# A change to a kernel

A Trainium2 kernel in raw Bass. Each change is traced through the code before it is run; then its result is given, and at the end why.

## The inputs

From the reference program:

~~~python
D_MODEL = 1024
BATCH = 1
SEQ = 128
DEPTH = 2
DEC_BATCH = 1
DEC_SEQ = 128
PAST_LEN = 128
GRID_W = 64
HD = 64
A_HEADS = 8
A_KV_HEADS = 2
A_GROUP = A_HEADS // A_KV_HEADS
WINDOW = 128
BLK = 128
B_HEADS = 4
B_HD = 64
C_HEADS = 8
C_NOPE = 64
C_ROPE = 32
C_V = 64
Q_LORA = 256
KV_LORA = 128
BRANCH_A = A_HEADS * HD
BRANCH_B = B_HEADS * 2 * B_HD
BRANCH_C = C_HEADS * C_V
IN_SPLITS = (A_HEADS * HD, A_KV_HEADS * HD, A_KV_HEADS * HD,
             B_HEADS * 2 * B_HD, B_HEADS * 2 * B_HD, B_HEADS * 2 * B_HD,
             Q_LORA, KV_LORA, C_ROPE, 3 * D_MODEL)
IN_COLS = sum(IN_SPLITS)
N_EXPERTS = 64
TOP_K = 6
N_GROUPS = 8
TOPK_GROUPS = 4
F_EXPERT = 256
F_SHARED = 256
ROUTED_SCALE = 2.5
QBLK = 128
ROPE_BASE = 10000.0
EPS = 1e-6
NEG = -1e30
kernel_name = "hybrid_diffusion_prefix_trunk_step"
~~~

The reference program's inputs, by name, type and shape:

~~~text
x_prompt: float32 [1, 128, 1024]
x_sample: float32 [1, 128, 1024]
cache_swa_k: float32 [1, 2, 128, 2, 64]
cache_swa_v: float32 [1, 2, 128, 2, 64]
cache_dif_k: float32 [1, 2, 128, 4, 2, 64]
cache_dif_v: float32 [1, 2, 128, 4, 128]
cache_mla_ckv: float32 [1, 2, 128, 128]
cache_mla_kpe: float32 [1, 2, 128, 32]
c: float32 [1, 1024]
c_ctx: float32 [1024]
w_mod: float32 [2, 1024, 6144]
b_mod: float32 [2, 6144]
norm_attn_pre: float32 [2, 1024]
norm_attn_post: float32 [2, 1024]
norm_ffn_pre: float32 [2, 1024]
norm_ffn_post: float32 [2, 1024]
w_in: float32 [2, 1024, 5792]
swa_sink: float32 [2, 8]
dif_lq1: float32 [2, 64]
dif_lk1: float32 [2, 64]
dif_lq2: float32 [2, 64]
dif_lk2: float32 [2, 64]
dif_subln: float32 [2, 128]
mla_q_norm: float32 [2, 256]
mla_w_uq: float32 [2, 256, 768]
mla_kv_norm: float32 [2, 128]
mla_w_ukv: float32 [2, 128, 1024]
w_branch_a: float32 [2, 512, 1024]
w_branch_b: float32 [2, 512, 1024]
w_branch_c: float32 [2, 512, 1024]
w_out: float32 [2, 1024, 1024]
router_w: float32 [2, 1024, 64]
router_bias: float32 [2, 64]
moe_w_gate: float32 [2, 64, 1024, 256]
moe_w_up: float32 [2, 64, 1024, 256]
moe_w_down: float32 [2, 64, 256, 1024]
shared_w_gate: float32 [2, 1024, 256]
shared_w_up: float32 [2, 1024, 256]
shared_w_down: float32 [2, 256, 1024]
~~~

## The kernel

This version passes the check below. Parts that the changes do not touch are left out, as marked.

~~~python
import math
from contextlib import ExitStack
import numpy as np
import concourse.bass as bass
from concourse import mybir
from concourse.bass import ds
F32 = mybir.dt.float32
I32 = mybir.dt.int32
U32 = mybir.dt.uint32
ALU = mybir.AluOpType
ACT = mybir.ActivationFunctionType
X = mybir.AxisListType.X
P = 128
D = 1024
KC = D // P
# ... lines 16 to 20 left out
A_HEADS, A_KV, HD = 8, 2, 64
B_HEADS = 4
C_HEADS, C_NOPE, C_ROPE, C_V = 8, 64, 32, 64
C_QK = C_NOPE + C_ROPE
# ... lines 25 to 35 left out
QA, KA, VA = 0, 512, 640
# ... lines 37 to 46 left out
L_GL01, L_UQ, L_GL, L_BR, L_OUT, L_SH = 34, 36, 37, 47, 53, 57
# ... lines 48 to 51 left out
PREP_JOBS = 25
# ... lines 53 to 57 left out
ATT = [(br, t, g) for br in "ABC" for t, n in ((0, 2), (1, 4)) for g in range(n)]
# ... lines 59 to 61 left out
    half = dim // 4
# ... lines 63 to 77 left out
def constants():
    tables = [np.eye(P, dtype=np.float32), np.ones((P, P), np.float32)]
    tables += rope_tables(HD, P, 0)
    tables += rope_tables(C_ROPE, C_QK, C_NOPE)
# ... lines 82 to 84 left out
    tables.append(np.repeat(T - np.arange(T, dtype=np.float32).reshape(2, P).T, 2, axis=1))
    lam = [[0.8 - 0.6 * math.exp(-0.3 * l), 1.0 - (0.8 - 0.6 * math.exp(-0.3 * l))] for l in range(DEPTH)]
    return np.concatenate(tables, axis=1), np.array(lam, np.float32)
def hybrid_layers(nc, a, o):
    with ExitStack() as ctx:
# ... lines 90 to 93 left out
        PS = ctx.enter_context(nc.psum_tensor("PS", [P, 8, 512], F32))
# ... lines 95 to 97 left out
        cst = {n: const[:, i * P:(i + 1) * P] for i, n in enumerate(CONSTS)}
# ... lines 99 to 109 left out
        sink = sb("sink", [P, A_HEADS])
        nsink = sb("nsink", [P, A_HEADS])
# ... lines 112 to 118 left out
        sinke = sb("sinke", [P, 2, 4])
# ... lines 120 to 146 left out
        w_ukv = view(4192, C_HEADS, C_NOPE + C_V)
# ... lines 148 to 150 left out
        qA = view(8192, 4, T)
# ... lines 152 to 155 left out
        kC = view(14208, C_HEADS, 384)
        vA = view(17280, 3, P)
# ... lines 158 to 164 left out
        lam_in = view(21248, 4, HD)
        lam_t = view(21504, 2, HD)
        qcn = view(21760, 2, T)
        ckvT = view(22272, 384)
# ... lines 169 to 226 left out
        prep_done, prep_ev = sem("prep_done"), sem("prep_ev")
        sink_exp = sem("sink_exp")
        lam_dot, lam_exp = sem("lam_dot"), sem("lam_exp")
        scores_done, negm_ready, prob_exp, prob_ready, prob_tr, probT_ready, pv_done, o_ready = (
            sem("scores_done"), sem("negm_ready"), sem("prob_exp"), sem("prob_ready"), sem("prob_tr"),
# ... lines 232 to 268 left out
        def _(sp):
            passes = sp.alloc_register("sp_passes")
            sp.reg_mov(passes, 0)
            for l in range(DEPTH):
                rounds = sp.snap(l * ROUNDS + sp.snap(passes, min_val=0, max_val=8) * PASS_ROUNDS)
                def load(n, dst, src, base=rounds):
                    sp.wait_ge(ring_free, (base + n // RING_SLOTS) * RING_SLOTS + n % RING_SLOTS + 1)
                    sp.dma_start(dst, src).then_inc(ring_in[n % RING_SLOTS], 16)
# ... lines 277 to 300 left out
            for i, name in enumerate(("y_prompt", "y_prompt", "y_sample", "y_sample")):
# ... lines 302 to 306 left out
        def _(pool):
# ... lines 308 to 315 left out
            for l in range(DEPTH):
# ... lines 317 to 335 left out
                pool.dma_start(st_kpe[:, 0:C_NOPE], at_layer(a["cache_mla_ckv"][0], l)[:, :, 0:C_NOPE].rearrange("o s d -> s (o d)")).then_inc(caches_in, 16)
                pool.dma_start(st_kpe[:, C_NOPE:C_QK], at_layer(a["cache_mla_kpe"][0], l).rearrange("o s d -> s (o d)")).then_inc(caches_in, 16)
                pool.dma_start(vA[:, 2, :], at_layer(a["cache_swa_v"][0], l).rearrange("o s h d -> s (o h d)")).then_inc(caches_in, 16)
# ... lines 339 to 341 left out
                for i, name in enumerate(("dif_lq1", "dif_lq2", "dif_lk1", "dif_lk2")):
                    pool.dma_start(lam_in[:, i, :], at_layer(a[name], l).broadcast_to([P, HD])).then_inc(lam_loaded, 16)
                pool.dma_start(lamc[:], at_layer(a["lam_consts"], l).broadcast_to([P, 2])).then_inc(lam_loaded, 16)
                pool.dma_start(sink[:], at_layer(a["swa_sink"], l).broadcast_to([P, A_HEADS])).then_inc(lam_loaded, 16)
                pool.dma_start(rbias[:], at_layer(a["router_bias"], l).broadcast_to([P, N_EXPERTS])).then_inc(lam_loaded, 16)
                pool.dma_start(w_kvk.rearrange("p k n -> p (k n)"), at_layer(a["w_kvk"], l).rearrange("o p n -> p (o n)")).then_inc(weights_in, 16)
                pool.dma_start(w_ukv.rearrange("p h n -> p (h n)"), at_layer(a["mla_w_ukv"], l).rearrange("o p n -> p (o n)")).then_inc(weights_in, 16)
# ... lines 349 to 351 left out
                pool.dma_start(at_layer(o["swa_v"][0], l).rearrange("o s h d -> s (o h d)"), vA[:, 0, :]).then_inc(state_out, 16)
# ... lines 353 to 357 left out
                pool.wait_ge(prep_ev, l * PREP_JOBS + 14)
# ... lines 359 to 410 left out
        def _(pe):
# ... lines 412 to 421 left out
            for l in range(DEPTH):
# ... lines 423 to 429 left out
                def normalised(call, t, src, bank, frees=0):
                    pe.wait_ge(xn_ready, l * 4 + (2 * call + t + 1))
                    for c in range(KC):
                        last = transpose(PS[:, bank + c // 4, (c % 4) * P:(c % 4 + 1) * P], src[:, t, c * P:(c + 1) * P])
# ... lines 434 to 440 left out
                def mod_batch(batch, frees=0, steps=range(MOD_BATCH)):
                    group, half = divmod(batch, 2)
# ... lines 443 to 455 left out
                def mod_transposes(group, quarters, frees=0):
                    pe.wait_ge(mod_staged, l * 3 + group + 1)
                    for i, q_ in enumerate(quarters):
# ... lines 459 to 476 left out
                def cached_keys():
# ... lines 478 to 481 left out
                    last.then_inc(prep_done, 1)
                    transpose(PS[:, 3, 0:P], st_ka)
                    transpose(PS[:, 3, P:2 * P], st_ckv)
                    transpose(PS[0:C_QK, 3, 2 * P:3 * P], st_kpe).then_inc(prep_done, 1)
# ... lines 486 to 534 left out
                def swap_heads(i, src, job):
                    projected(job)
                    if i > 2:
                        pe.wait_ge(prep_ev, l * PREP_JOBS + i)
                    pe.matmul(PS[:, 7, :], cst["swap_ab"], src, start=True, stop=True).then_inc(prep_done, 1)
                project(4, L_QD[1])
                swap_heads(2, qA[:, :, P:T], 1)
# ... lines 542 to 566 left out
                for k in range(KC):
                    last = pe.matmul(PS[0:C_QK, 0, T:2 * T], w_kvk[:, k, C_NOPE:C_NOPE + C_QK], hT[:, k, :],
# ... lines 569 to 575 left out
                def prep_bank(i):
                    if i >= 5:
                        pe.wait_ge(prep_ev, l * PREP_JOBS + i - 4)
# ... lines 579 to 582 left out
                pe.matmul(PS[0:C_QK, b, P:T], cst["swap_c"][0:C_QK, 0:C_QK], kC[0:C_QK, 0, P:T], start=True, stop=True).then_inc(prep_done, 1)
# ... lines 584 to 586 left out
                last.then_inc(prep_done, 1)
                pe.wait_ge(prep_ev, l * PREP_JOBS + 5)
                pe.wait_ge(sq_ready, l * 2 + 1)
                for c in range(2):
                    last = pe.matmul(PS[:, 7, 0:T], ones, sq_lora[:, c, :], start=(c == 0), stop=(c == 1))
                last.then_inc(ssq_ready, 1)
                project_rows(Z_VD + 1, L_VD[1])
                gate_job(0)
                pe.wait_ge(ssq_read, l * NORMS + 1)
                pe.wait_ge(sq_ready, l * 2 + 2)
                pe.matmul(PS[:, 7, 0:T], ones, sq_lora[:, 2, :], start=True, stop=True).then_inc(ssq_ready, 1)
                gate_job(1)
                arrived(L_UQ)
                pe.wait_ge(mod_read, l * 3 + 3)
                pe.wait_ge(lora_ready, l * 2 + 1)
                w = ring[:, L_UQ % RING_SLOTS, 0:2 * C_HEADS * C_QK].rearrange("p (k n) -> p k n", k=2)
                for i in range(4):
                    b = prep_bank(7 + i)
                    for h in range(2):
                        for k in range(2):
                            last = pe.matmul(PS[0:C_QK, b, h * T:(h + 1) * T], w[:, k, (2 * i + h) * C_QK:(2 * i + h + 1) * C_QK],
                                             qcn[:, k, :], start=(k == 0), stop=(k == 1))
                            if i == 0 and h == 0 and k == 0:
                                release(last)
                    last.then_inc(prep_done, 1)
                project(Z_GL + 2, L_GL)
                for i in range(2):
                    b = prep_bank(11 + i)
                    pe.wait_ge(prep_ev, l * PREP_JOBS + 9 + 2 * i)
                    pe.matmul(PS[0:C_QK, b, :], cst["swap_c"][0:C_QK, 0:C_QK], qC[0:C_QK, 4 * i:4 * i + 4, P:T],
                              start=True, stop=True).then_inc(prep_done, 1)
                pe.wait_ge(lora_ready, l * 2 + 2)
                b = prep_bank(13)
                transpose(PS[:, b, 0:P], kA[:, 0:P])
                transpose(PS[:, b, P:2 * P], ckvT[:, 0:P])
                transpose(PS[:, b, 2 * P:2 * P + C_QK], kC[0:C_QK, 0, 0:P], C_QK).then_inc(prep_done, 1)
# ... lines 623 to 629 stand in the diff
                              start=True, stop=True).then_inc(prep_done, 1)
                def scores(u):
                    br, t, g = ATT[u]
                    b = 2 + 2 * (u % 2)
                    q0, k0, kn = t * P, t * P, P + t * P
                    if u < 2:
                        pe.wait_ge(prep_ev, l * PREP_JOBS + (21, 23)[u])
                    else:
                        pe.wait_ge(prob_exp, (l * UNITS + u - 1) * 4)
# ... lines 639 to 647 stand in the diff
                            h = (n // 2) * g + j
                            last = pe.matmul(PS[:, b + m, j * kn:(j + 1) * kn], qB[HD * m:HD * (m + 1), h, q0:q0 + P],
                                             kB[HD * m:HD * (m + 1), h, k0:k0 + kn], start=True, stop=True)
                        else:
                            h = n * g + i
                            last = pe.matmul(PS[:, b, i * kn:(i + 1) * kn], qC[0:C_QK, h, q0:q0 + P],
                                             kC[0:C_QK, h, k0:k0 + kn], start=True, stop=True)
                    last.then_inc(scores_done, 1)
                def transposes(u):
                    br = ATT[u][0]
                    pe.wait_ge(prob_ready, l * UNITS + u + 1)
                    if u >= 1:
                        pe.wait_ge(probT_ready, l * UNITS + u)
                    for i in range(2 if br == "B" else 4):
                        last = transpose(PS[:, 6, i * P:(i + 1) * P], prob[:, u % 2, i * P:(i + 1) * P])
                    last.then_inc(prob_tr, 1)
                def weighted_values(u):
                    br, t, g = ATT[u]
                    pe.wait_ge(probT_ready, l * UNITS + u + 1)
                    if u >= 1:
                        pe.wait_ge(o_ready, l * UNITS + u)
                    heads = (2 if t == 0 else 1) if br == "B" else (4 if t == 0 else 2)
                    for kt in range(t + 1):
                        for i in range(heads):
# ... lines 672 to 678 stand in the diff
                                v = vC[:, tile, h * C_V:(h + 1) * C_V]
                            if br == "B":
# ... lines 681 to 687 stand in the diff
                            else:
                                last = pe.matmul(out, v, weights, start=(kt == 0), stop=(kt == t), skip_group_check=True)
                    last.then_inc(pv_done, 1)
                def branch_part(j, n):
                    half, jj = divmod(j, 4)
                    b = BRANCH_BANKS[j % 3]
                    src, br = ((qA, 0), (qC, 2), (qB, 1))[n]
                    if n == 0 and j >= 3:
                        pe.wait_ge(merged_ready, l * KC + j - 2)
                    if jj == 0:
                        arrived(L_BR + 3 * half + br)
                    w = wide(L_BR + 3 * half + br)
                    for k in range(4):
                        last = pe.matmul(PS[:, b + n // 2, (n % 2) * T:(n % 2 + 1) * T], w[:, k, jj * P:(jj + 1) * P], src[:, k, :],
                                         start=(k == 0), stop=(k == 3))
                        if n == 0 and k == 0 and jj == 0:
                            release(last, 1 if half == 0 else 3)
                    if n == 2:
                        last.then_inc(branch_done, 1)
                for s in range(UNITS + 2):
                    if s < UNITS:
                        scores(s)
                    if s // 2 + 4 < 12:
                        gate_job(s // 2 + 4, (s % 2,))
                    if s == UNITS - 1:
                        pe.wait_ge(z_ev, l * projections_out(Z_JOBS - 1) + projections_out(Z_GL + 11))
                        branch_part(0, 0)
                    if s == UNITS:
                        branch_part(1, 0)
                    if 1 <= s <= UNITS:
                        transposes(s - 1)
                    if s >= 2:
                        weighted_values(s - 2)
                pe.wait_ge(od_scaled, l + 1)
# ... lines 722 to 773 left out
                def shared_gate_up(t, steps=range(KC)):
                    for k in steps:
                        if t == 0 and k % 4 == 0:
                            arrived(L_SH + k // 4)
                        last = pe.matmul(PS[:, 2 + t, :], h2T[:, k, t * P:(t + 1) * P], wide(L_SH + k // 4)[:, k % 4, :],
                                         start=(k == 0), stop=(k == KC - 1))
                        if t == 1 and k == 4:
                            release(last)
                    if k == KC - 1:
                        last.then_inc(shared_gu, 1)
                def shared_transposes(t):
                    pe.wait_ge(shared_hid, l * 2 + t + 1)
                    for f in range(2):
                        last = transpose(PS[:, 2 + t, f * P:(f + 1) * P], sh_rows[:, t, f * P:(f + 1) * P])
                        if t == 0 and f == 0:
                            release(last)
                    last.then_inc(shid_tr, 1)
                def shared_down(t, parts=range(2)):
                    if t == 0:
                        arrived(L_SH + 2)
                    pe.wait_ge(shid_ready, l * 2 + t + 1)
                    pe.wait_ge(htok_ready, l * 4 + 2 * t + 2)
                    for half in parts:
                        for f in range(2):
                            last = pe.matmul(PS[:, 4 + 2 * t + half, :], shid[:, f, t * P:(t + 1) * P],
                                             down_slot(L_SH + 2)[:, f, half * HALF:(half + 1) * HALF],
                                             start=(f == 0), stop=(f == 1), skip_group_check=True)
                    return last
                pe.wait_ge(rw_in, (l + 1) * 16)
                router(0, frees=2)
                for half in range(2):
                    token_rows(0, half)
                shared_gate_up(0, range(6))
                normalised(1, 1, xn2, 6)
                shared_gate_up(0, range(6, 7))
                logits(0)
                router(1)
                shared_gate_up(0, range(7, KC))
# ... lines 812 to 818 stand in the diff
                r0 = N_EXPERTS
                pe.matmul(PS[:, 0, r0:r0 + 2], ahead, sel[:, 0, 0:2], start=True, stop=True, skip_group_check=True)
                pe.matmul(PS[:, 0, r0 + 2:r0 + 4], ahead, sel[:, 1, 0:2], start=True, stop=False, skip_group_check=True)
                pe.matmul(PS[:, 0, r0 + 2:r0 + 4], ones, sel[:, 0, 0:2], start=False, stop=True, skip_group_check=True).then_inc(ranks_done, 1)
# ... lines 823 to 829 stand in the diff
                    last.then_inc(first_done, 1)
                    for t in range(2):
                        last = pe.matmul(PS[:, 1, 2:4], first_hot[:, t, :], h2x[:, t, D:D + 2], start=(t == 0), stop=(t == 1), skip_group_check=True)
                    last.then_inc(first_done, 1)
                shared_transposes(0)
                pe.wait_ge(gw_ready, l + 1)
                pe.wait_ge(first_hot_ready, pe.snap(before_l + l) * 4 + 4)
                first_tokens()
                shared_down(0, range(1))
                shared_transposes(1)
                shared_down(0, range(1, 2))
                release(shared_down(1))
                pe.wait_ge(npass_ready, l + 1)
                apart(pe)
                npass = pe.value_load(npass_i[0:1, 0:1], min_val=1, max_val=4)
                with pe.Fori(0, npass) as p:
                    q = pe.snap(before_l + p)
                    base = pe.snap(q * PASS_ROUNDS)
                    done = pe.snap(q * N_EXPERTS)
                    pairs = pe.snap(q * PAIRS)
                    pe_gathers = [pe.snap(q * (16 * len(range(i, PAIRS, XG)))) for i in range(XG)]
                    def transpose_lists():
                        pe.wait_ge(list_ready, q + 1)
                        apart(pe)
                        for e in range(2):
                            last = pe.matmul(PS[e * CAP:(e + 1) * CAP, 2, 0:PAIRS], lists, ident[0:N_EXPERTS, e:N_EXPERTS:2],
                                             start=True, stop=True)
                        last.then_inc(list_tr, 1)
                    def gate_up(g):
                        if g:
                            pe.wait_ge(xe_ready, done + (2 * g + 2))
                        for k in range(KC):
                            if g == 0 and k % 4 == 0:
                                pe.wait_ge(xe_ready, done + (k // 4 + 1))
                            for e in range(2):
# ... lines 865 to 871 stand in the diff
                                                 start=(k == 0), stop=(k == KC - 1), skip_group_check=True)
                                if e == 0 and (k == 4 or (k == 0 and g >= 1)):
                                    release(last, 2)
                        last.then_inc(gu_done, 1)
                    def transpose_hidden(g):
                        pe.wait_ge(hid_ready, done + (2 * g + 2))
                        for f in range(2):
                            last = transpose(PS[:, 0, f * P:(f + 1) * P], hid_rows[:, f * P:(f + 1) * P])
                            if f == 0 and g == 0:
                                release(last, 2)
                        last.then_inc(hid_tr, 1)
                    def down(g):
                        arrived_pair(6 * g + 4, base)
                        pe.wait_ge(hidT_ready, pairs + (g + 1))
                        if g >= 1:
                            pe.wait_ge(og_ready, done + 2 * g)
                        for half in range(2):
                            if g == 0 and half:
                                pe.wait_ge(xe_ready, done + 4)
                            for f in range(2):
                                for e in range(2):
                                    w = down_slot(6 * g + 4 + e)
                                    last = pe.matmul(PS[e * CAP:(e + 1) * CAP, 2 + half, :], hid[:, f, e * CAP:(e + 1) * CAP],
                                                     w[:, f, half * HALF:(half + 1) * HALF], start=(f == 0), stop=(f == 1), skip_group_check=True)
                            last.then_inc(down_done, 1)
                    def transpose_inputs(g, half, frees=0):
                        bank = 3 if g <= 1 and half else 1
                        if half == 0:
                            pe.wait_ge(xg_in[g % XG], pe_gathers[g % XG] + 16 * (g // XG + 1))
                        if g >= 1 and not (g == 1 and half):
                            pe.wait_ge(xe_ready, done + (2 * g + half))
                        for c in range(4):
                            last = transpose(PS[:, bank, c * P:(c + 1) * P], xg[:, g % XG, (4 * half + c) * P:(4 * half + c + 1) * P])
                            if c == 0 and frees:
# ... lines 906 to 948 left out
        def _(act):
# ... lines 950 to 957 left out
            for l in range(DEPTH):
                before_l = act.snap(passes, min_val=0, max_val=8)
                def squares(dst, src):
                    act.activation(dst, src, ACT.Square).then_inc(sq_ready, 1)
                def sum_of_squares(i, src, junk):
                    act.activation(junk, src, ACT.Square, accum_out=sums[:, i:i + 1]).then_inc(sum_done, 1)
# ... lines 964 to 973 left out
                for t in range(2):
                    for half, cols in enumerate(HALVES):
# ... lines 976 to 987 left out
                for j in range(2):
                    act.activation(qA[:, 2 * j:2 * j + 2, :], halves(projected(j)), ACT.Copy).then_inc(z_ev, 1)
                b = projected(2)
                act.activation(kA[:, 0:T], b[:, 0:T], ACT.Copy).then_inc(z_ev, 1)
                act.activation(vA[:, 0:2, :], halves(b[:, T:2 * T]), ACT.Copy).then_inc(z_ev, 1)
                for j in (3, 4):
                    if j == 4:
                        stage_mod(1)
                    act.activation(qB[:, 2 * j - 6:2 * j - 4, :], halves(projected(j)), ACT.Copy).then_inc(z_ev, 1)
                for j in (5, 6):
                    act.activation(kB[:, 2 * j - 10:2 * j - 8, 0:T], halves(projected(j)), ACT.Copy).then_inc(z_ev, 1)
                act.wait_ge(lam_dot, l + 1)
                act.activation(lame[:, 0:2], lame[:, 2:4], ACT.Exp).then_inc(lam_exp, 1)
                act.activation(qcT, halves(projected(Z_QC)), ACT.Copy).then_inc(z_ev, 1)
                b = projected(Z_KVC)
                act.activation(kvcT, b[:, 0:T], ACT.Copy).then_inc(z_ev, 1)
                act.activation(kC[0:C_QK, 0, 0:T], b[0:C_QK, T:2 * T], ACT.Copy).then_inc(z_ev, 1)
                act.wait_ge(z_ev, l * projections_out(Z_JOBS - 1) + projections_out(Z_KVC))
                squares(sq_lora[:, 0:2, :], qcT)
                squares(sq_lora[:, 2, :], kvcT)
                stage_mod(2)
                for j in range(2):
                    act.activation(vB[:, 0:2, j * T:(j + 1) * T], halves(projected(Z_VD + j)), ACT.Copy).then_inc(z_ev, 1)
                def gate_tanh(g):
                    act.activation(gates[:, 2 * g:2 * g + 2, :], halves(projected(Z_GL + g)), ACT.Tanh, scale=0.5).then_inc(z_ev, 1)
                act.wait_ge(post_sums, l + 1)
                for g in range(4):
                    if g == 2:
                        act.wait_ge(rows_out, (l + 1) * MOD_BATCH * 16)
                    gate_tanh(g)
                def exponentiate(u):
                    br, t, g = ATT[u]
                    act.wait_ge(negm_ready, l * UNITS + u + 1)
                    b = 2 + 2 * (u % 2)
                    n, kn = (4, P) if t == 0 else (2, 2 * P)
                    if u >= 2:
                        act.wait_ge(prob_tr, l * UNITS + u - 1)
                    if br == "A":
# ... lines 1026 to 1032 stand in the diff
                def copy_probT(u):
                    n = 2 if ATT[u][0] == "B" else 4
                    act.wait_ge(prob_tr, l * UNITS + u + 1)
                    if u >= 2:
                        act.wait_ge(pv_done, l * UNITS + u - 1)
                    act.activation(probT[:, u % 2, 0:n * P], PS[:, 6, 0:n * P], ACT.Copy).then_inc(probT_ready, 1)
                def square_differences(u):
                    br, t, g = ATT[u]
                    act.wait_ge(o_ready, l * UNITS + u + 1)
                    for i in (2 * g, 2 * g + 1) if t == 0 else (B_HEADS + g,):
                        if i:
                            act.wait_ge(od_sum, l * 2 * B_HEADS + i)
                        act.activation(od_sq, od[:, i, :], ACT.Square, accum_out=od_ssq[:, i:i + 1]).then_inc(od_sum, 1)
                act.wait_ge(prep_ev, l * PREP_JOBS + PREP_JOBS)
                for s in range(UNITS + 1):
                    if s < UNITS:
                        exponentiate(s)
                    if s % 2 == 1 and s // 2 + 4 < 12:
                        gate_tanh(s // 2 + 4)
                    if s >= 1:
                        copy_probT(s - 1)
                    if 10 <= s <= 15:
                        square_differences(s - 4)
                for i in range(2):
                    act.wait_ge(od_tr, l * 2 + i + 1)
                    act.activation(qB[:, 2 * i:2 * i + 2, :], halves(bank(4 + i)), ACT.Copy, scale=subl[:, 0:1]).then_inc(od_ready, 1)
                act.wait_ge(state_out, (l + 1) * 6 * 16)
                def branch_sums(t, parts=(0, 1)):
                    for half in parts:
                        cols = HALVES[half]
                        act.wait_ge(wout_done, l * 4 + 2 * t + half + 1)
                        sum_of_squares(4 + 4 * t + half, bank(4 + 2 * t + half), xn2[:, t, cols])
                def residual_sums(t):
                    for half, cols in enumerate(HALVES):
                        act.wait_ge(x1_ready, l * 4 + 2 * t + half + 1)
# ... lines 1068 to 1133 left out
                for t in range(2):
                    for half, cols in enumerate(HALVES):
# ... lines 1136 to 1139 left out
        def _(dve):
# ... lines 1141 to 1162 left out
            for l in range(DEPTH):
# ... lines 1164 to 1167 left out
                def rstd(n, src, channels, scratch, eps=EPS):
                    var, y, t = scratch
                    dve.wait_ge(ssq_ready, l * NORMS + n + 1)
                    ve.tensor_scalar(var, src, 1.0 / channels, eps, ALU.mult, ALU.add).then_inc(ssq_read, 1)
# ... lines 1172 to 1208 left out
                def take_gains(i, t, rows, rows_in):
                    dve.wait_ge(postb_in, (l * 2 + rows_in) * 2 * 16)
                    for half, cols in enumerate(HALVES):
                        dve.wait_ge(sum_done, l * SUMS + 2 * i + half + 1)
                        step.add(ve.tensor_tensor(rows[:, t, cols], PS[:, 4 + 2 * t + half, :], postb[:, t, cols], ALU.mult))
                def add_rows(r, t, rows, done):
                    for half, cols in enumerate(HALVES):
# ... lines 1216 to 1232 left out
                def mod_add(group, halves):
                    dve.wait_ge(mod_tr, l * 3 + group + 1)
                    src = PS[:, (1, 5, 6)[group], :].rearrange("p (a b g r) -> p a g b r", a=2, b=2, g=4)
                    for a_ in halves:
# ... lines 1237 to 1239 left out
                        ins = ve.tensor_tensor(dst, src[:, a_, :, :, 0:2], bias, ALU.add)
# ... lines 1241 to 1253 left out
                def prep(i):
                    dve.wait_ge(prep_done, l * PREP_JOBS + i + 1)
                    return PS[:, 7 if 2 <= i <= 4 else 2 + i % 5, :]
                b = prep(0)
                ve.tensor_copy(kB[:, :, T:T + P], b.rearrange("p (h s) -> p h s", h=4)).then_inc(prep_ev, 1)
                b = prep(1)
                step(ve.tensor_copy(kA[:, T:T + P], b[:, 0:P]))
                step(ve.tensor_copy(ckvT[:, T:T + P], b[:, P:2 * P]))
                ve.tensor_copy(kC[C_NOPE:C_QK, :, T:T + P], per_column(b[C_NOPE:C_QK, 2 * P:3 * P], [C_ROPE, C_HEADS, P], 1)).then_inc(prep_ev, 1)
                dve.wait_ge(lam_loaded, (l + 1) * 7 * 16)
                step(ve.tensor_scalar(nsink[:], sink[:], -1.0, None, ALU.mult))
# ... lines 1265 to 1272 left out
                def rotate_heads(i, dst):
                    b = prep(i).rearrange("p (h s) -> p h s", h=4)
                    rotate(dst[:, :, P:T], b, per_column(cst["cos_ab"], [P, 4, P], 1), per_column(cst["sin_ab"], [P, 4, P], 1), rope4).then_inc(prep_ev, 1)
                    dve.wait_ge(prep_ev, l * PREP_JOBS + i + 1)
                rotate_heads(2, qA)
# ... lines 1278 to 1286 left out
                    ins = ve.scalar_tensor_tensor(out=post_sb[:, i, :], in0=post_sb[:, i, :], scalar=ROOT_SCALE, in1=post_pack[:, 2 * i + 1, :],
                                                  op0=ALU.mult, op1=ALU.mult)
                    if i == 0:
                        step(ins)
                    else:
                        ins.then_inc(post_sums, 1)
                dve.wait_ge(lam_exp, l + 1)
                step(ve.tensor_tensor(lame[:, 2:3], lame[:, 1:2], lame[:, 0:1], ALU.subtract))
                step(ve.tensor_tensor(lame[:, 3:4], lame[:, 2:3], lamc[:, 0:1], ALU.subtract))
                b = prep(5)
                step(rotate(kA[:, P:T], b[:, 0:P], cst["cos_ab"], cst["sin_ab"], rope_t[:, 0:P]))
                rk = slice(C_NOPE, C_QK)
                step(rotate(kC[rk, 0, P:T], b[rk, P:T], cst["cos_c"][rk, :], cst["sin_c"][rk, :], rope_t[rk, P:T]))
                ve.tensor_copy(kC[rk, 1:C_HEADS, 0:T], kC[rk, 0:1, 0:T].broadcast_to([C_ROPE, C_HEADS - 1, T])).then_inc(prep_ev, 1)
                b = prep(6)
                ve.tensor_copy(state[:, 0:512], b).then_inc(prep_ev, 1)
                r = rstd(0, PS[:, 7, 0:T], Q_LORA, norm_scratch(19968, T))
                step(ve.scalar_tensor_tensor(out=qcn[:, 0, :], in0=qcT[:, 0, :], scalar=parT[:, 64:65], in1=r, op0=ALU.mult, op1=ALU.mult))
                ve.scalar_tensor_tensor(out=qcn[:, 1, :], in0=qcT[:, 1, :], scalar=parT[:, 65:66], in1=r, op0=ALU.mult, op1=ALU.mult).then_inc(lora_ready, 1)
                dve.wait_ge(lora_ready, l * 2 + 1)
                r = rstd(1, PS[:, 7, 0:T], KV_LORA, norm_scratch(19968, T))
                ve.scalar_tensor_tensor(out=ckvT[:, 0:T], in0=kvcT, scalar=parT[:, 66:67], in1=r, op0=ALU.mult, op1=ALU.mult).then_inc(lora_ready, 1)
                dve.wait_ge(lora_ready, l * 2 + 2)
                for i in range(4):
                    b = prep(7 + i)
                    ve.tensor_copy(qC[0:C_QK, 2 * i:2 * i + 2, :], b[0:C_QK, :].rearrange("p (h t) -> p h t", h=2)).then_inc(prep_ev, 1)
                dve.wait_ge(prep_ev, l * PREP_JOBS + 11)
                qk = slice(0, C_QK)
                for i in range(2):
                    b = prep(11 + i)[qk].rearrange("p (h s) -> p h s", h=4)
                    rotate(qC[qk, 4 * i:4 * i + 4, P:T], b, per_column(cst["cos_c"][qk, :], [C_QK, 4, P], 1),
                           per_column(cst["sin_c"][qk, :], [C_QK, 4, P], 1), rope4[qk]).then_inc(prep_ev, 1)
                    dve.wait_ge(prep_ev, l * PREP_JOBS + 12 + i)
                b = prep(13)
                step(ve.tensor_copy(state[:, 512:768], b[:, 0:2 * P]))
# ... lines 1322 to 1328 stand in the diff
                def row_maxima(u):
                    br, t, g = ATT[u]
                    dve.wait_ge(scores_done, l * UNITS + u + 1)
                    b = 2 + 2 * (u % 2)
# ... lines 1333 to 1347 stand in the diff
                    br, t, g = ATT[u]
                    n, kn = (4, P) if t == 0 else (2, 2 * P)
                    dve.wait_ge(prob_exp, (l * UNITS + u + 1) * 4)
                    s, r = psums[:, u % 2, 0:n], prec[:, u % 2, 0:n]
                    if br == "A":
                        dve.wait_ge(sink_exp, l * 6 + u + 1)
                        step(ve.tensor_tensor(s, s, sinke[:, u % 2, 0:n], ALU.add))
                    step(ve.reciprocal(r, s))
                    if br == "B":
                        step(ve.tensor_scalar(r[:, n // 2:n], r[:, n // 2:n], lame[:, 3:4], None, ALU.mult))
                    pr = prob[:, u % 2, :].rearrange("p (i k) -> p i k", k=kn)
                    ins = ve.tensor_tensor(pr, pr, per_column(r, [P, n, kn], 2), ALU.mult)
                    if br == "B":
                        step(ins)
                        ins = ve.tensor_tensor(prob[:, u % 2, 0:T], prob[:, u % 2, 0:T], prob[:, u % 2, T:2 * T], ALU.add)
                    ins.then_inc(prob_ready, 1)
                def heads_out(u):
                    br, t, g = ATT[u]
                    dve.wait_ge(pv_done, l * UNITS + u + 1)
                    q_ = {"A": qA, "C": qC}.get(br)
                    if br == "B":
                        if t == 0 and g == 0:
                            dve.wait_ge(state_out, (l + 1) * 6 * 16)
                        i, n = t * B_HEADS + (2 - t) * g, 2 - t
                        ins = ve.tensor_copy(od[:, i:i + n, :], PS[:, 7, 0:n * P].rearrange("p (h d) -> p h d", h=n))
                    elif t == 0:
                        ins = ve.tensor_copy(q_[:, 2 * g:2 * g + 2, 0:P], PS[:, 7, 0:T].rearrange("p (h s) -> p h s", h=2))
                    else:
                        ins = ve.tensor_copy(q_[:, g, P:T], PS[:, 7, 0:P])
                    ins.then_inc(o_ready, 1)
                for s in range(UNITS + 3):
                    late = s >= UNITS - 2
                    if s < UNITS and not late:
                        row_maxima(s)
# ... lines 1382 to 1461 left out
                def first_tokens():
                    for j in range(4):
                        t, e = divmod(j, 2)
# ... lines 1465 to 1525 left out
                            pstep(ve.tensor_scalar(ranks[:], ranks[:], float(CAP), None, ALU.add))
                            first_tokens()
                    first_row(uses + 1)
                    assert pstep.n == PASS_STEPS, pstep.n
                dve.reg_add(passes, passes, npass)
                step = Chain(tail_step, l * TAIL_STEPS)
                for t in range(2):
                    take_gains(6 + t, t, moe_scaled, 2)
                r = both_roots(6)
                for t in range(2):
                    add_rows(r[:, t:t + 1], t, moe_scaled, x_ready)
                assert step.n == TAIL_STEPS, step.n
def rows_by_partition(w):
    rows, n = w.shape[-2:]
    lead = w.shape[:-2]
    v = w.reshape(*lead, rows // P, P, n)
    return np.ascontiguousarray(np.moveaxis(v, -3, -2)).reshape(*lead, P, rows // P * n)
def pack_blocks(w):
    out = np.zeros((DEPTH, LOADS, P, 2048), np.float32)
    for l in range(DEPTH):
        def put(n, matrix):
            packed = rows_by_partition(matrix)
            out[l, n, :, :packed.shape[-1]] = packed
        for batch in range(6):
            for b in range(MOD_BATCH):
                put(L_MOD[batch] + b, w["w_mod"][l][256 * b:256 * (b + 1), 1024 * batch:1024 * (batch + 1)])
        w_in = w["w_in"][l]
        for j in range(2):
            heads = [w_in[:, QA + 256 * (m % 2) + HD * (2 * j + m // 2):][:, :HD] for m in range(4)]
            put(L_QA[j], np.concatenate(heads, axis=1))
        for n, c0 in ((L_KVA, KA), (L_QD[0], QD), (L_QD[1], QD + 256), (L_KD[0], KD), (L_KD[1], KD + 256),
                      (L_VD[0], VD), (L_VD[1], VD + 256), (L_QC, QC)):
            put(n, w_in[:, c0:c0 + 256])
        for j in range(2):
            put(L_GL01 + j, w_in[:, GL + 256 * j:GL + 256 * (j + 1)])
# ... lines 1561 to 1569 stand in the diff
                put(L_OUT + 2 * half + rows, w["w_out"][l][512 * rows:512 * rows + 512, 512 * half:512 * half + 512])
            put(L_SH + rows, gate_up[512 * rows:512 * rows + 512])
        put(L_SH + 2, w["shared_w_down"][l])
    return out
def pack_post(w):
    out = np.zeros((DEPTH, MOD_BATCH, 32, 4, T), np.float32)
    rows = (w["b_mod"][:, 2 * D:3 * D], w["norm_attn_post"], w["b_mod"][:, 5 * D:6 * D], w["norm_ffn_post"])
    for i, row in enumerate(rows):
        out[:, :, 0:2, i, :] = row.reshape(DEPTH, MOD_BATCH, 1, T)
    return out.reshape(DEPTH, P, 4 * T)
def pack_experts(w):
    gate_up = np.concatenate([w["moe_w_gate"], w["moe_w_up"]], axis=3)
    gate_up = gate_up.reshape(DEPTH, N_EXPERTS, 2, 4, P, 2 * F_EXPERT).transpose(0, 1, 2, 4, 3, 5).reshape(DEPTH, N_EXPERTS, 2, P, 2048)
    down = rows_by_partition(w["moe_w_down"]).reshape(DEPTH, N_EXPERTS, 1, P, 2048)
    parts = np.concatenate([gate_up, down], axis=2).reshape(DEPTH, PAIRS, 2, 3, P, 2048)
    return np.ascontiguousarray(parts.transpose(0, 1, 3, 4, 2, 5)).reshape(DEPTH, PAIRS, 3, P, 4096)
_INS = ["x_prompt", "x_sample", "cache_swa_k", "cache_swa_v", "cache_dif_k", "cache_dif_v", "cache_mla_ckv",
        "cache_mla_kpe", "c", "c_ctx", "b_mod", "norm_attn_pre", "norm_ffn_pre",
        "swa_sink", "dif_lq1", "dif_lk1", "dif_lq2", "dif_lk2", "dif_subln", "mla_q_norm",
        "mla_kv_norm", "mla_w_ukv", "router_bias"]
_OUTS = {"y_prompt": (1, P, D), "y_sample": (1, P, D), "swa_k": (1, DEPTH, P, A_KV, HD), "swa_v": (1, DEPTH, P, A_KV, HD),
         "dif_k": (1, DEPTH, P, B_HEADS, 2, HD), "dif_v": (1, DEPTH, P, B_HEADS, 2 * HD), "ckv": (1, DEPTH, P, KV_LORA),
         "kpe": (1, DEPTH, P, C_ROPE)}
def kernel(**inputs):
    import concourse.bacc as bacc
    from concourse.bass_utils import run_bass_kernel_spmd
    nc = bacc.Bacc("TRN2", target_bir_lowering=False, num_devices=1)
    tables, lams = constants()
    arrays = {name: np.ascontiguousarray(inputs[name]) for name in _INS}
    arrays["consts"], arrays["lam_consts"] = tables, lams
    weights = {name: np.asarray(v) for name, v in inputs.items()}
    arrays["post_pack"] = pack_post(weights)
    arrays["blocks"], arrays["expert_blocks"] = pack_blocks(weights), pack_experts(weights)
    arrays["w_kvk"] = rows_by_partition(weights["w_in"][:, :, KVC:KVC + KV_LORA + C_ROPE])
    arrays["w_router"] = rows_by_partition(weights["router_w"])
# ... lines 1605 to 1610 left out
~~~

## The check

Each version is built for the chip and then run in the instruction-level simulator with its race detector on. The run must end, and the outputs must be finite and agree with the reference within bounds. A version can fail by a data race, a semaphore race, a deadlock, NaN or inf, wrong values, a read of memory that it has not written, or a refusal by the build. The simulator fills memory that was never written with NaN and refuses most reads of bytes that still belong to an earlier tile.

## Change 1, to the kernel above

~~~diff
--- before.py
+++ after.py
@@ -623,7 +623,8 @@
                 gate_job(3)
                 for h in range(C_HEADS):
                     b = prep_bank(14 + h)
-                    pe.matmul(PS[0:C_NOPE, b, 0:384], w_ukv[:, h, 0:C_NOPE], ckvT, start=True, stop=True).then_inc(prep_done, 1)
+                    odd = h % 2 * C_NOPE
+                    pe.matmul(PS[odd:odd + C_NOPE, b, 0:384], w_ukv[:, h, 0:C_NOPE], ckvT, start=True, stop=True).then_inc(prep_done, 1)
                 for t in range(3):
                     b = prep_bank(22 + t)
                     pe.matmul(PS[:, b, :], ckvT[:, t * P:(t + 1) * P], w_ukv[:, :, C_NOPE:C_NOPE + C_V],
@@ -639,9 +640,9 @@
                     n = 4 if t == 0 else 2
                     for i in range(n):
                         if br == "A":
-                            h = n * g + i
-                            kv, c = h // 4, h % 4
-                            last = pe.matmul(PS[:, b, i * kn:(i + 1) * kn], qA[HD * kv:HD * (kv + 1), c, q0:q0 + P],
+                            j, kv = divmod(i, 2)
+                            c = (n // 2) * g + j
+                            last = pe.matmul(PS[:, b + kv, j * kn:(j + 1) * kn], qA[HD * kv:HD * (kv + 1), c, q0:q0 + P],
                                              kA[HD * kv:HD * (kv + 1), k0:k0 + kn], start=True, stop=True)
                         elif br == "B":
                             j, m = divmod(i, 2)
@@ -672,7 +673,7 @@
                             h = heads * g + i
                             tile = kt + t
                             if br == "A":
-                                v = vA[:, tile, (h // 4) * HD:(h // 4 + 1) * HD]
+                                v = vA[:, tile, (i % 2) * HD:(i % 2 + 1) * HD]
                             elif br == "B":
                                 v = vB[:, tile, h * P:(h + 1) * P]
                             else:
@@ -681,7 +682,7 @@
                                 out = PS[:, 7, i * P:(i + 1) * P]
                             else:
                                 out = PS[HD * (i % 2):HD * (i % 2) + HD, 7, (i // 2) * P:(i // 2 + 1) * P]
-                            blk = i * (t + 1) + kt
+                            blk = (i % 2 * (heads // 2) + i // 2 if br == "A" else i) * (t + 1) + kt
                             weights = probT[:, u % 2, blk * P:(blk + 1) * P]
                             if br == "B":
                                 last = pe.matmul(out, weights, v, start=(kt == 0), stop=(kt == t), skip_group_check=True)
@@ -812,7 +813,7 @@
                 logits(1)
                 for half in range(2):
                     token_rows(1, half)
-                shared_gate_up(1, range(5))
+                shared_gate_up(1, range(6))
                 pe.wait_ge(sel_ready, l + 1)
                 pe.matmul(PS[:, 0, 0:N_EXPERTS], ones, sel[:, 0, :], start=True, stop=False)
                 pe.matmul(PS[:, 0, 0:N_EXPERTS], ones, sel[:, 1, :], start=False, stop=True)
@@ -823,7 +824,7 @@
                 for t in range(2):
                     last = transpose(PS[0:N_EXPERTS, 1, P + t * P:P + (t + 1) * P], sel[:, t, :])
                 last.then_inc(keys_tr, 1)
-                shared_gate_up(1, range(5, KC))
+                shared_gate_up(1, range(6, KC))
                 def first_tokens():
                     for t in range(2):
                         last = pe.matmul(PS[:, 1, 0:2], first_hot[:, t, :], tok_column[:, 2 * t:2 * t + 2], start=(t == 0), stop=(t == 1))
@@ -865,7 +866,7 @@
                                 n = 6 * g + 2 * (k // 4) + e
                                 if k % 4 == 0 and e == 0:
                                     arrived_pair(n, base)
-                                if g == 0 and k == 2 and e == 0:
+                                if g == 0 and k == 3 and e == 0:
                                     transpose_lists()
                                 w = ring[:, n % RING_SLOTS, :].rearrange("p (k c) -> p k c", k=4)
                                 last = pe.matmul(PS[e * CAP:(e + 1) * CAP, 0, :], xe[:, k, e * CAP:(e + 1) * CAP], w[:, k % 4, :],
@@ -1026,7 +1027,7 @@
                         act.activation(sinke[:, u % 2, 0:n], sinke[:, u % 2, 0:n], ACT.Exp).then_inc(sink_exp, 1)
                     for i in range(n):
                         m, j = divmod(i, n // 2)
-                        src = PS[:, b + m, j * kn:(j + 1) * kn] if br == "B" else PS[:, b, i * kn:(i + 1) * kn]
+                        src = PS[:, b + m, j * kn:(j + 1) * kn] if br in "AB" else PS[:, b, i * kn:(i + 1) * kn]
                         act.activation(prob[:, u % 2, i * kn:(i + 1) * kn], src, ACT.Exp,
                                        scale=(C_QK if br == "C" else HD) ** -0.5, bias=negm[:, u % 2, i:i + 1],
                                        accum_out=psums[:, u % 2, i:i + 1]).then_inc(prob_exp, 4 // n)
@@ -1322,7 +1323,8 @@
                 ve.tensor_copy(state[:, 768:800], b[:, 2 * P + C_NOPE:2 * P + C_QK]).then_inc(prep_ev, 1)
                 for h in range(C_HEADS):
                     b = prep(14 + h)
-                    ve.tensor_copy(kC[0:C_NOPE, h, :], b[0:C_NOPE, 0:384]).then_inc(prep_ev, 1)
+                    odd = h % 2 * C_NOPE
+                    ve.tensor_copy(kC[0:C_NOPE, h, :], b[odd:odd + C_NOPE, 0:384]).then_inc(prep_ev, 1)
                 for t in range(3):
                     b = prep(22 + t)
                     ve.tensor_copy(vC[:, t, :], b).then_inc(prep_ev, 1)
@@ -1333,15 +1335,16 @@
                     n, kn = (4, P) if t == 0 else (2, 2 * P)
                     scale = (C_QK if br == "C" else HD) ** -0.5
                     m = negm[:, u % 2, 0:n]
-                    if br == "B":
+                    if br in "AB":
                         s = PS[:, b:b + 2, 0:(n // 2) * kn].rearrange("p m (j k) -> p m j k", k=kn)
                         step(ve.reduce_max(m.rearrange("p (m j) -> p m j", m=2), s, X))
                     else:
                         step(ve.reduce_max(m, PS[:, b, :].rearrange("p (i k) -> p i k", k=kn), X))
                     if br == "A":
-                        ns = nsink[:, n * g:n * g + n]
+                        ns = nsink[:].rearrange("p (m c) -> p m c", m=2)[:, :, (n // 2) * g:(n // 2) * (g + 1)]
+                        m, e = (v.rearrange("p (m j) -> p m j", m=2) for v in (m, sinke[:, u % 2, 0:n]))
                         step(ve.scalar_tensor_tensor(out=m, in0=m, scalar=-scale, in1=ns, op0=ALU.mult, op1=ALU.min))
-                        ve.tensor_tensor(sinke[:, u % 2, 0:n], m, ns, ALU.subtract).then_inc(negm_ready, 1)
+                        ve.tensor_tensor(e, m, ns, ALU.subtract).then_inc(negm_ready, 1)
                     else:
                         ve.tensor_scalar(m, m, -scale, None, ALU.mult).then_inc(negm_ready, 1)
                 def normalise(u):
@@ -1561,9 +1564,10 @@
         put(L_UQ, w["mla_w_uq"][l])
         for j in range(10):
             put(L_GL + j, w_in[:, GL + 256 * (j + 2):GL + 256 * (j + 3)])
+        by_slots = w["w_branch_a"][l].reshape(A_KV, A_HEADS // A_KV, HD, -1).swapaxes(0, 1).reshape(A_HEADS * HD, -1)
         for half in range(2):
-            for b, name in enumerate(("w_branch_a", "w_branch_b", "w_branch_c")):
-                put(L_BR + 3 * half + b, w[name][l][:, 512 * half:512 * half + 512])
+            for b, matrix in enumerate((by_slots, w["w_branch_b"][l], w["w_branch_c"][l])):
+                put(L_BR + 3 * half + b, matrix[:, 512 * half:512 * half + 512])
         gate_up = np.concatenate([w["shared_w_gate"][l], w["shared_w_up"][l]], axis=1)
         for rows in range(2):
             for half in range(2):
~~~

### Trace

1. Hunks, in order.
 - Jobs 14+h: output moves to `PS[odd:odd+C_NOPE, b, 0:384]`, odd = 0 or 64.
 - Branch A scores: head (kv, c) goes to bank `b + kv`, column block j.
 - Weighted values: `v` is chosen by `i % 2`.
 - `blk` is permuted for A.
 - `shared_gate_up(1, ...)` is split at 6 in place of 5, in two hunks (bank 3).
 - `transpose_lists()` moves from k == 2 to k == 3 (bank 2).
 - ACT exp reads `b + m` for A as well.
 - DVE copy of jobs 14+h reads partitions odd:odd+64.
 - `row_maxima` reads two banks for A, with strided views of `nsink`, `negm` and `sinke`.
 - Host: rows of `w_branch_a` are reordered.

2. Jobs 14+h. For h=0 the output is partitions 0:64, for h=1 64:128, for h=7 64:128. M = 64 starting at partition 64 is a legal column tile, since the Trainium skill's TensorE page lets the output start at 0/32/64/96. Each matmul is a single start/stop group in its own bank, so no accumulation is disturbed. The DVE copy has one PSUM input at partition 64 and an SBUF output at 0; its lanes read what PE wrote, after `prep(14 + h)` waits for `prep_done`. Both sides compute `odd` from the same h. This matches.

3. Bank map of the prep jobs: DVE uses `2 + i % 5` outside 2..4. Job 20 is in bank 2, job 21 in bank 3, job 22 in bank 4, job 23 in bank 5, job 24 in bank 6. `prep_ev` reaches l*25 + i + 1 when job i is evacuated: the wait for `+ 11` after jobs 7..10 confirms the count. `prep_bank(i)` waits for i - 4, which is the evacuation of job i - 5. The rotation itself stays sound.

4. Head mapping. t=0: n=4, g=0 gives i=0..3 → (j,kv) = (0,0),(0,1),(1,0),(1,1), c=0,0,1,1; g=1 gives c=2,3. t=1: n=2, j=0, c=g for g=0..3, kn=256, columns 0:256 of banks b and b+1. All eight heads 4*kv+c are covered once. ACT uses i = m*(n/2)+j and reads `PS[:, b + m, j*kn...]`, so the prob order is kv-major. The `reduce_max` output view `(m j)` has the same order.

5. Sink. `nsink` viewed as m=2, c=4, sliced `(n // 2) * g : (n // 2) * (g + 1)`: t=0, g=1 gives c 2:4; t=1, g=3 gives c 3:4. Index 4*m+c is the head, so it fits. The generator's tuple is evaluated before `m` is rebound, so both views come from the old tensors. `sinke` stays kv-major, as does `psums`, so `normalise` adds matching entries.

6. Weighted values, t=0, heads=4: i=0,1,2,3 → slots 0,2,1,3. i=1 means kv=1, j=0, kv-major slot 2: right. Output goes to partitions 64*(i%2), column i//2, so kv is the partition half. t=1: heads=2, blk = (i%2)*2+kt, matching kn=256 split in two blocks. `heads_out` writes `qA[:, 2g:2g+2, 0:P]` or `qA[:, g, P:T]`, exactly the c columns that this unit alone has read. The host reorder (2,4,64)→(4,2,64) gives row c*128+kv*64, the same layout as `qA`.

7. Does the wait in `scores` still cover the banks? For u=0, b = 2, and the new matmuls write banks 2 and 3. The unchanged wait is `pe.wait_ge(prep_ev, l * PREP_JOBS + (21, 23)[u])`, i.e. 21: jobs 0..20 evacuated. That covers bank 2 (job 20) only. Bank 3 holds job 21, h = 7, whose evacuation brings `prep_ev` to 22.

8. Could another PE wait close it? Between the matmul of job 21 and `scores(0)` come `prep_bank(22)`, `(23)` and `(24)`, waiting for 18, 19 and 20. `gate_job(3)` precedes job 14. The loop starts with `scores(0)` at s=0 with nothing between. So the strongest DVE progress PE knows from these waits is 21. DVE reads job 21 right after job 20: `kC[0:C_NOPE, 7, :]` from `PS[64:128, 3, 0:384]`. With job 20's increment PE may issue i=0 into bank 2 and then i=1 into `PS[:, 3, 0:128]`, on all 128 partitions. The read of partitions 64:128, columns 0:128 is unordered with that write. The bytes overlap, and so does bank × quadrant, which the Trainium skill's PSUM page calls a collision.

9. Same question for u=1: b = 4, banks 4 and 5. The wait for 23 covers job 22 in bank 4; job 23 in bank 5 needs 24. `gate_job(4, (0,))` lies between, and its body is left out, but the fault at u=0 does not depend on it.

10. u=2 returns to banks 2,3 with `prob_exp` at (u-1)*4 = 4, all exps of unit 0 done, and those exps followed the row maxima. Both banks are covered from there. Branch B already used b+1 later in the loop, on the same wait.

11. Moved work. `shared_gate_up(1, range(6))` adds k=5; the release at k==4 stays inside the first range and the order of ring releases is kept. `arrived` at k=4 happens in the t=0 call. `transpose_lists` at k==3 writes bank 2 while the group is open in bank 0; different banks, and it still precedes `down(0)`. Nothing breaks here.

12. Operands: the 4-D PSUM read over two banks has the shape already used for B; `scalar_tensor_tensor` has SBUF inputs in the same quadrant. No refusal is visible.

13. Ranking: the arithmetic and layouts agree, so values would be right if timing allowed. The unmatched access is score i=1 of unit 0 into bank 3 against the DVE copy of job 21, with no ordering edge in either layer. A race detector should report it at the first layer's attention, before any output comparison. The forecast is a data race.

Verdict before the run: it fails with a data race (chance of passing: 5 in 100).

### Result

The version failed with a data race.

~~~text
PsumBankConflict: PSUM bank conflict (core 0): PE WRITE(PS) and the earlier DVE READ(PS) both use PSUM bank 3, partitions 64-95, and nothing orders them: the earlier instruction is DVE instruction #113 and engine PE is only synchronized with DVE instructions through #112.
Prior Instruction I-10306 : DVE TensorCopy wait:S[prep_done]>=22 out=[dt.float32@region_set+16896:[[23936, 64], [1, 384]]] in=[dt.float32@PS_set+263680:[[4096, 64], [1, 384]]]  update:S[prep_ev]++1
Current Instruction I-2199 :  PE Matmult out=[dt.float32@PS_set+1536:[[4096, 128], [1, 128]]] in=[dt.float32@region_set+1544192:[[23936, 64], [1, 128]], dt.float32@region_set+1540096:[[23936, 64], [1, 128]]] start_tensor_calc=True stop_tensor_calc=True tile_size=(64, 128) tile_position=(64, 0) 
~~~

## Trying a fix

Steps 7 and 8 found this fault: PE's write is score i=1 of unit 0, first in bank 3, while DVE #113 is the copy of job 21, `prep_done` 22; the wait for 21 leaves PE at #112. Step 9's second wait, 23, misses job 23 in bank 5 likewise. The waits need 22 and 24.

~~~diff
--- before.py
+++ after.py
@@ -635,5 +635,5 @@
                     q0, k0, kn = t * P, t * P, P + t * P
                     if u < 2:
-                        pe.wait_ge(prep_ev, l * PREP_JOBS + (21, 23)[u])
+                        pe.wait_ge(prep_ev, l * PREP_JOBS + (22, 24)[u])
                     else:
                         pe.wait_ge(prob_exp, (l * UNITS + u - 1) * 4)
~~~

Count 22 orders both banks of unit 0 after jobs 20 and 21, and 24 orders banks 4 and 5 after jobs 22 and 23. DVE evacuates all 25 jobs before its first row maxima, so neither count can deadlock. Later units wait for exponentials that already cover both banks. The remaining risk is a second fault in the other hunks, such as the moved shared and expert work; their printed order looks sound. Chance of passing: 92 in 100.

The patched version passed the check.

The patched version passed, so the two new counts give the order that the check asks for; it was not run on a chip. The patch cures the fault and keeps every part of the change. It gives up the room to start unit 0 before job 21 is copied out and unit 1 before job 23 is. No run tested the count for unit 1, or any other hunk, alone.

## Why change 1 failed

The deciding rule is the Trainium skill's PSUM rule, which the check also enforces: accesses by two engines to one bank and quadrant must be ordered. Before the change unit 0 wrote bank 2 alone and unit 1 bank 4 alone, so the counts 21 and 23 were enough.

A chip could be harmed too. An overlap raises `PSUM_COLLISION` with wrong reads, and the score could overwrite columns 0 to 127 before they reach `kC` head 7. The chip case was not run.

The trace in hindsight. Steps 7 and 8 decided the case and hold: step 7 counts the increment that the wait lacks, and step 8 shows that the `prep_bank` waits do not supply it. The partitions 64-95 in the message are the first quadrant of the 64:128 that step 8 gives.

Step 9's doubt about unit 1 rests partly on the left-out body of `gate_job`, and the failing run stopped before showing it. The patched version waits for 24 there. It also passed with the remapped heads, sink views and host rows of steps 4 to 6 and the moved work of step 11, so those closures stand in the simulator.

To carry over. When a change makes a matmul stage write one more PSUM bank, find the last earlier access to the added bank, in the quadrants it writes, by each other engine. Then recount whether a wait that the matmul's engine passes before the write, in the stage or ahead of it, covers that access, directly or through another engine's wait.
